# A change to a kernel

A Trainium2 kernel in raw Bass. Each change is traced through the code before it is run; then its result is given, and at the end why.

## The inputs

From the reference program:

~~~python
D_MODEL = 1024
BATCH = 1
SEQ = 128
DEPTH = 1
DEC_BATCH = 1
DEC_SEQ = 512
PAST_LEN = 256
GRID_W = 64
HEAD_DIM = 64
HEADS_A = 8
KV_HEADS_A = 2
GROUP_A = HEADS_A // KV_HEADS_A
HEADS_B = 4
VDIM_B = 2 * HEAD_DIM
WIDTH_A = HEADS_A * HEAD_DIM
WIDTH_B = HEADS_B * VDIM_B
N_EXPERTS = 16
EXPERT_DIM = 1024
CAPACITY_FACTOR = 2
Q_BLOCK = 128
ROPE_THETA = 10000.0
EPS = 1e-6
SPLIT_SIZES = (HEADS_A * HEAD_DIM, KV_HEADS_A * HEAD_DIM, KV_HEADS_A * HEAD_DIM,
               HEADS_B * 2 * HEAD_DIM, HEADS_B * 2 * HEAD_DIM, HEADS_B * VDIM_B,
               D_MODEL, D_MODEL)
IN_WIDTH = sum(SPLIT_SIZES)
kernel_name = 'hybrid_diffusion_gqa_diffattn_ecmoe_step'
~~~

The reference program's inputs, by name, type and shape:

~~~text
x_prompt: float32 [1, 128, 1024]
x_sample: float32 [1, 512, 1024]
cache_attn_k: float32 [1, 1, 256, 2, 64]
cache_attn_v: float32 [1, 1, 256, 2, 64]
cache_diff_k: float32 [1, 1, 256, 4, 2, 64]
cache_diff_v: float32 [1, 1, 256, 4, 128]
c: float32 [1, 1024]
c_ctx: float32 [1024]
w_mod: float32 [1, 1024, 6144]
b_mod: float32 [1, 6144]
g_attn_norm: float32 [1, 1024]
g_ffn_norm: float32 [1, 1024]
w_in: float32 [1, 1024, 4352]
g_q_norm: float32 [1, 64]
g_k_norm: float32 [1, 64]
lambda_q1: float32 [1, 4, 64]
lambda_k1: float32 [1, 4, 64]
lambda_q2: float32 [1, 4, 64]
lambda_k2: float32 [1, 4, 64]
g_diff_norm: float32 [1, 128]
w_branch_a: float32 [1, 512, 1024]
w_branch_b: float32 [1, 512, 1024]
w_out: float32 [1, 1024, 1024]
w_router: float32 [1, 1024, 16]
w_exp_gate: float32 [1, 16, 1024, 1024]
w_exp_up: float32 [1, 16, 1024, 1024]
w_exp_down: float32 [1, 16, 1024, 1024]
g_final: float32 [1024]
~~~

## The kernel

This version passes the check below. Parts that the changes do not touch are left out, as marked.

~~~python
from contextlib import ExitStack
import concourse.bass as bass
from concourse import mybir
F32 = mybir.dt.float32
F32R = mybir.dt.float32r
U32 = mybir.dt.uint32
ALU = mybir.AluOpType
ACT = mybir.ActivationFunctionType
AX = mybir.AxisListType
P = 128
D = 1024
KD = D // P
LAT, CTX = 512, 128
TOK = LAT + CTX
NT = TOK // P
NTL = LAT // P
PAST = 256
HD = 64
HA, KVA = 8, 2
HB = 4
MAPS = HA + 2 * HB
KMAPS = KVA + 2 * HB
KEYS = PAST + TOK
KT = KEYS // P
KTL = (PAST + LAT) // P
NE = 16
CAPL, CAPC = 2 * LAT // NE, 2 * CTX // NE
# ... lines 28 to 30 left out
NW = 512
CH = 2048
HALF = CH // 2
NRAW, NHL = 4, 6
ESLOT = 20
SETS = 3
# ... lines 37 to 39 left out
GEMMS = [("qa", 512, 8), ("qb", 512, 8), ("kv", 256, 8), ("kb", 512, 8), ("vb", 512, 8),
# ... lines 41 to 66 left out
def gemm_half(j, hh):
    return 2 * CHUNK["gemm", j, hh // 2] + hh % 2
# ... lines 69 to 71 left out
HALVES_B = gemm_half(5, 0)
SPLITS = [h for h in range(DENSE_HALVES) if STREAM[h // 2][0] == "gemm"]
SPLIT_OF = {h: n for n, h in enumerate(SPLITS)}
# ... lines 75 to 85 left out
MOD_COUNT = {e: 5 + n for n, e in enumerate(MOD_TURNS)}
# ... lines 87 to 97 left out
FIRST_CHUNK = {b: 4 * n for n, b in enumerate(EXPERT_BLOCKS)}
HEAD = [h for p in range(HA // 2) for h in (p, p + HA // 2)] + list(range(HA, MAPS))
# ... lines 100 to 141 stand in the diff
T_SELM, T_SELP = 1098, 1100
T_W = 1104
# ... lines 144 to 170 left out
def build(nc, x_prompt, x_sample, cache_attn_k, cache_attn_v, cache_diff_k, cache_diff_v, c, c_ctx,
# ... lines 172 to 175 left out
    ctx = ExitStack()
    with ctx:
        def sb(name, shape, dt=F32):
            return ctx.enter_context(nc.sbuf_tensor(name, shape, dt))
        def sem(name):
            return ctx.enter_context(nc.semaphore(name))
# ... lines 182 to 194 left out
        row_inv = sb("row_inv", [P, 8])
# ... lines 196 to 199 left out
        rows = sb("rows", [P, SETS, NE], U32)
# ... lines 201 to 205 left out
        def at(name, offset, shape, dt=F32):
            size = 4
            for n in shape[1:]:
                size *= n
            assert offset + size <= room, (name, offset + size, room)
            return nc.alloc_sbuf_tensor_at(name, shape, dt, offset=base + offset)
        NCH = len(STREAM)
        ident = tab[:, T_ID:T_ID + P]
# ... lines 214 to 216 left out
        one = tab[:, T_ONES:T_ONES + 1]
        RING = 151584
# ... lines 219 to 225 left out
        va_n = at("va_n", 76800, [P, KT, P])
        vb_n = at("vb_n", 83968, [P, KT, HB * P])
        x_n = at("x_n", 98304, [P, NT, D])
        q_n = at("q_n", 98304, [P, NT, MAPS, HD])
        T0 = 118784
# ... lines 231 to 238 left out
        k_n = at("k_n", T0 + 8192, [P, 2, KMAPS, 2, HD])
        k_ctx = at("k_ctx", T0 + 18432, [P, KMAPS, HD])
        vec = at("vec", T0 + 8192, [81, P])
        lam_w = at("lam_w", T0 + 8704, [P, 4, HB, HD])
# ... lines 243 to 256 stand in the diff
        yt_lo = at("yt_lo", 61440, [P, 8, TOK], F32R)
        mt_hi = at("mt_hi", 81920, [P, KD, TOK], F32R)
        mt_lo = at("mt_lo", 102400, [P, KD, TOK], F32R)
# ... lines 260 to 275 left out
        count = at("count", 5120, [NE, TOK])
# ... lines 277 to 298 left out
        early = [at(f"early{n}", o, [P, CH]) for n, o in enumerate((73728, 133120))]
# ... lines 300 to 314 left out
        y_lq = at("y_lq", 10240, [P, 2, 256])
        g_fin_q = at("g_fin_q", 12288, [P, 256])
# ... lines 317 to 322 stand in the diff
        x1_quarters = x1_dram.rearrange("t (q n) -> (t q) n", q=4)
        x2_quarters = x2_dram.rearrange("t g n -> (t g) n")
        ps = ctx.enter_context(nc.psum_tensor("ps", [P, 8 * 512], F32))
        def bank(b, lo=0, hi=512, rows=slice(None)):
            return ps[rows, 512 * b + lo:512 * b + hi]
# ... lines 328 to 335 left out
        s_ss = sem("s_ss"); s_rs = sem("s_rs"); s_xn = sem("s_xn"); s_xt = sem("s_xt")
        s_hth = sem("s_hth"); s_htl = sem("s_htl"); s_spill = sem("s_spill"); s_refill = sem("s_refill")
        s_acc = sem("s_acc"); s_free_d = sem("s_free_d"); s_free_a = sem("s_free_a")
        s_qsq = sem("s_qsq"); s_qss = sem("s_qss"); s_qrs = sem("s_qrs"); s_vah = sem("s_vah")
# ... lines 340 to 349 stand in the diff
        s_graw = [sem(f"s_graw{n}") for n in range(4)]; s_gacc = sem("s_gacc"); s_gate2 = sem("s_gate2")
        s_gb = sem("s_gb"); s_xr = sem("s_xr")
        s_x1 = sem("s_x1"); s_rawf = sem("s_rawf"); s_x1out = sem("s_x1out"); s_ss2 = sem("s_ss2"); s_rs2 = sem("s_rs2")
        s_xf = sem("s_xf"); s_x2t = sem("s_x2t"); s_x0 = sem("s_x0")
# ... lines 354 to 356 left out
        s_quarter = sem("s_quarter"); s_affp = sem("s_affp"); s_x2out = sem("s_x2out")
        s_xgd = [sem("s_xgd0"), sem("s_xgd1")]; s_xgt = sem("s_xgt"); s_xe = sem("s_xe"); s_xe0 = sem("s_xe0"); s_xt0 = sem("s_xt0"); s_xg0 = [sem(f"s_xg0{v}") for v in range(SETS)]
        s_silu2 = sem("s_silu2"); s_hm = sem("s_hm"); s_ht2 = sem("s_ht2")
        s_front = sem("s_front"); s_xl2 = sem("s_xrows"); s_last = sem("s_last"); s_lss = sem("s_lss")
# ... lines 361 to 367 stand in the diff
        def rope(eng, x, heads, t, tmp):
            cos = tab2[:, T_COS - T_KEPT + 64 * t:T_COS - T_KEPT + 64 * t + 64]
            sin = tab2[:, T_SIN - T_KEPT + 64 * t:T_SIN - T_KEPT + 64 * t + 64]
            n = heads * HD
# ... lines 372 to 382 left out
        for kind, j, q in STREAM:
# ... lines 384 to 390 left out
            name, n, kt = GEMMS[j]
            if name in W_IN_COL:
                per = CH // n
# ... lines 394 to 411 left out
        def raw_half(tensor, h):
            cols = slice((h % 2) * HALF, (h % 2 + 1) * HALF)
# ... lines 414 to 422 left out
        def split_hi(act, h):
            if h % 2 == 0:
                if h // 2 == FIRST:
                    act.wait_ge(s_rawf, 16)
                else:
                    act.wait_ge(s_raw[(h // 2) % NRAW], raw_count[h // 2])
            n = SPLIT_OF[h]
            if n >= NHL:
                act.wait_ge(s_half, SPLITS[n - NHL] + 1)
            act.activation(w_hi[:, n % NHL, :], raw_half(raw, h), ACT.Copy).then_inc(s_hi, 1)
        def split_lo(dve, h):
            n = SPLIT_OF[h]
            dve.wait_ge(s_hi, n + 1)
            dve.tensor_tensor(raw_half(raw_lo, h), raw_half(raw, h), w_hi[:, n % NHL, :].bitcast(F32), ALU.subtract)\
               .then_inc(s_lo, 1)
        def key_maps(group):
            kind, _, g = group
# ... lines 440 to 474 stand in the diff
            if t < NT - 1:
                eng.wait_ge(s_acc, (NT - 1) * j + t + 1)
            else:
                eng.wait_ge(s_half, gemm_half(j, halves_of(j) - 1) + 1)
# ... lines 479 to 492 left out
        def _(sp):
# ... lines 494 to 498 left out
            for n in LOADS:
                parts = chunks[n]
                if n == CHUNK["gemm", 14, 1]:
                    sp.wait_ge(s_half, gemm_half(11, 3) + 1)
# ... lines 503 to 526 stand in the diff
                    continue
                if n >= NRAW:
                    last_use = n - NRAW if n - NRAW != FIRST else n - 2 * NRAW
                    sp.wait_ge(s_half, 2 * last_use + 2)
                for rows, src in parts:
                    k = src.shape[1]
                    if STREAM[n][0] == "part":
                        dst = raw[rows, n % NRAW, :].rearrange("p (k s n) -> p k s n", k=k, s=2)
# ... lines 535 to 589 left out
            for t in range(NTL):
                sp.wait_ge(s_fy, t + 2)
# ... lines 592 to 598 stand in the diff
            return h.rearrange("p (c j a) -> p c j a", j=2, a=32)
        def pairs_of(b):
            return b.rearrange("p (c a j) -> p c j a", j=2, a=32)
        @block.tensor
        def _(pe):
            def product(j, stat_hi, stat_lo, after_half=None, before_half=None, before_tile=None):
                nh = halves_of(j)
                _, n, kt = GEMMS[j]
                per = HALF // n
                for hh in range(0 if j else 3, nh):
                    h = gemm_half(j, hh)
                    if before_half and (j, hh) != (5, 0):
                        before_half(hh)
# ... lines 612 to 619 stand in the diff
                        after_half(0)
                        continue
                    for t in range(NT):
# ... lines 623 to 629 left out
                        for kk in range(per):
                            k = per * hh + kk
                            first, last = k == 0, k == kt - 1
# ... lines 633 to 739 left out
            def hth(k, tt):
                return ht[:, HT_HI[k], tt]
            def htl(k, tt):
                return ht[:, HT_LO[k], tt]
# ... lines 744 to 750 stand in the diff
                elif u == "ctx":
                    pe.wait_ge(s_free_a, 2 * NT)
                else:
# ... lines 754 to 760 stand in the diff
                    sources = [k_cache[:, x, :, :] for x in key_maps(group)]
                else:
                    sources = [k_n[:, u - 1, x, :, :] for x in key_maps(group)]
                for i, src in enumerate(sources):
                    mm = pe.transpose(bank(6 + n % 2, i * P, (i + 1) * P), src.rearrange("p a d -> p (a d)"), ident)
                mm.then_inc(s_ktr, 1)
# ... lines 767 to 793 left out
            first_step(3).then_inc(s_half, 4 // 2)
            first_step(4)
            first_step(5).then_inc(s_half, 1)
# ... lines 797 to 830 stand in the diff
                        rows = slice(HD * f, HD * f + HD)
                        mm = pe.matmul(bank(b + f, 0, KEY_PAIRS * P), q_t[rows, m % 4, tt], keys_t[rows, x, :],
                                       start=True, stop=True)
                else:
# ... lines 835 to 879 stand in the diff
                hi, lo = hi_half(h, NW)[:, k, :], lo_half(h, NW)[:, k, :]
                for t in tiles:
                    b, tt = bank(product_bank(5, t)), slice(t * P, (t + 1) * P)
                    pe.matmul(b, hth(k, tt), hi, start=(k == 0), stop=False)
# ... lines 884 to 933 stand in the diff
                  .then_inc(s_yms, 1)
# ... lines 935 to 962 left out
            for j in range(5, 15):
                name = GN[j]
                def before_tile(hh, t):
# ... lines 966 to 970 left out
                        turn(TURNS[j, hh, t])
# ... lines 972 to 978 stand in the diff
                    if j in (6, 8):
                        pe.wait_ge(s_yl, 4 if j == 6 else 8)
                    o = 0 if name[1] == "a" else 4
                    product(j, lambda k, tt: yt_hi[:, o + k, tt], lambda k, tt: yt_lo[:, o + k, tt],
# ... lines 983 to 1088 left out
        def _(act):
# ... lines 1090 to 1094 left out
            end_b = HALVES_B
# ... lines 1096 to 1119 left out
            act.dma_start(ht_dram.bitcast(F32), ht[:, 0:SPILLED, :].bitcast(F32)).then_inc(s_spill, 16)
            def key_copy(group):
# ... lines 1122 to 1127 stand in the diff
                    maps = key_maps(group)
                    dst = keys_t[:, maps[0]:maps[-1] + 1, u * P:(u + 1) * P]
                act.activation(dst, bank(6 + n % 2, 0, dst.shape[1] * P).rearrange("p (m c) -> p m c", c=P), ACT.Copy)\
                   .then_inc(s_kev, 1)
            def lead(j, stop, begin=0):
                for hh in range(begin, halves_of(j)):
                    h = gemm_half(j, hh) + 2
                    if h < stop:
                        split_hi(act, h)
# ... lines 1137 to 1160 left out
            lead(2, end_b)
            for t in range(NT):
                square_of(2, t, P)
# ... lines 1164 to 1178 stand in the diff
                    if hh == 3:
# ... lines 1180 to 1238 stand in the diff
                act.activation(y_sq[:, h % 2, :], y_t[:, 4 + h, :], ACT.Square).then_inc(s_ysq, 1)
            def mean_of_head(h):
# ... lines 1241 to 1377 left out
        def _(dve):
# ... lines 1379 to 1453 left out
            def lead(j, stop, begin=0):
                for hh in range(begin, halves_of(j)):
                    h = gemm_half(j, hh) + 2
                    if h < stop:
                        split_lo(dve, h)
# ... lines 1459 to 1522 left out
            dve.wait_ge(s_half, HALVES_B)
            def row_max(s):
                _, t = UNITS[s]
# ... lines 1526 to 1572 stand in the diff
                dve.tensor_tensor(yt_lo[:, i, :], y_t[:, i, :], yt_hi[:, i, :].bitcast(F32), ALU.subtract)\
                   .then_inc(s_yl, 1)
# ... lines 1575 to 1609 left out
            def residual_of(j, t):
                cols = slice((j - 13) * NW, (j - 12) * NW)
# ... lines 1612 to 1879 left out
        def _(pool):
# ... lines 1881 to 1938 left out
                pool.sem_inc(s_kan, 1)
            pool.wait_ge(s_free_a, 2 * NT)
# ... lines 1941 to 1947 stand in the diff
                cols, o = KTL * P if t < NTL else P, 2 * i % 8
                a, b = prob_row(2 * i)[:, 0:cols], prob_row(2 * i + 1)[:, 0:cols]
                g = 2 * HB + p - PLAIN
                pool.wait_ge(s_inv, i + 1)
                if p < PLAIN:
# ... lines 1953 to 1961 stand in the diff
            pool.wait_ge(s_half, gemm_half(12, 1) + 1)
# ... lines 1963 to 2057 left out
def kernel(**inputs):
# ... lines 2059 to 2064 left out
    for name in _INS:
        a = _np.ascontiguousarray(inputs[name])
        arrays[f"in_{name}_dram"] = a
        args.append(nc.dram_tensor(f"in_{name}_dram", a.shape, _mybir.dt.from_np(a.dtype), kind="ExternalInput").ap())
    a = table_of_constants()
    arrays["in_constants_dram"] = a
    args.append(nc.dram_tensor("in_constants_dram", a.shape, _mybir.dt.float32, kind="ExternalInput").ap())
    for i, shape in enumerate(_OUTS):
        args.append(nc.dram_tensor(f"out_{i}_dram", shape, _mybir.dt.float32, kind="ExternalOutput").ap())
# ... lines 2074 to 2076 left out
~~~

## The check

Each version is built for the chip and then run in the instruction-level simulator with its race detector on. The run must end, and the outputs must be finite and agree with the reference within bounds. A version can fail by a data race, a semaphore race, a deadlock, NaN or inf, wrong values, a read of memory that it has not written, or a refusal by the build. The simulator fills memory that was never written with NaN and refuses most reads of bytes that still belong to an earlier tile.

## Change 1, to the kernel above

~~~diff
--- before.py
+++ after.py
@@ -100,42 +100,27 @@
 PAIRS = MAPS // 2
 UNITS = [(2 * p + i, t) for p in range(PAIRS) for t in range(NT) for i in range(2)]
 U_LAST = {m: max(s for s, u in enumerate(UNITS) if u[0] == m) for m in range(MAPS)}
-LAG = 2
-PREP = {m: max(-1, NT * (m // 2) - 4 + m % 2) for m in range(MAPS)}
-QUERY_SLOTS = {PREP[m] for m in range(2, MAPS)}
 PUS = [(p, t) for p in range(PAIRS) for t in range(NT)]
 PLAIN = PAIRS - HB
-BLOCKS = [(p, b) for p in range(PAIRS) for b in range(3)]
-BLK_OF = {i: BLOCKS.index((p, min(t // 2, 2))) for i, (p, t) in enumerate(PUS)}
-BLK_END = {BLK_OF[i]: i for i in range(len(PUS))}
-SLOTS = len(PUS) + LAG + 3
-PIECES, Q_PIECES, P_PIECES = [], {}, {}
-for _i in range(-1, SLOTS):
-    for _m in range(MAPS):
-        if PREP[_m] == _i:
-            Q_PIECES[_m] = []
-            for _part in range(2):
-                Q_PIECES[_m].append(len(PIECES))
-                PIECES.append(("q", _m, _part))
-    if 0 <= _i - LAG < len(PUS):
-        _p, _t = PUS[_i - LAG]
-        P_PIECES[_i - LAG] = []
-        _tiles = range((KTL if _t < NTL else 1) * (2 if _p < PLAIN else 1))
-        for _o in range(0, len(_tiles), 4):
-            P_PIECES[_i - LAG].append(len(PIECES))
-            PIECES.append(("dve" if _o == 8 else "act", _i - LAG, _tiles[_o:_o + 4]))
+VALUE_PARTS = 3
+TURNED = []
+for _p, _t in PUS:
+    TURNED.append((TURNED[-1] if TURNED else 0) + (2 if _p < PLAIN else 1))
+KB, KBL = KEYS // 32, (PAST + LAT) // 32
 HT_HI = [2 * (KD - 1 - _k) for _k in range(KD)]
 HT_LO = [2 * (KD - 1 - _k) + 1 for _k in range(KD)]
-SPILLED = 3
-def pieces_before(kind, n):
-    return sum(1 for p in PIECES[:n + 1] if p[0] == kind)
+SPILLED = 10
 KEY_PAIRS = 3
 V_TILE = [0, 2, 3, 1, 4, 5]
-KEY_GROUPS = [("a", 0, 0), ("b", 0, 0), ("b", 0, 1), ("a", 1, 0), ("a", 2, 0), ("a", "ctx", 0), ("b", "ctx", 0),
-              ("b", 1, 0), ("b", 1, 1), ("b", 2, 0), ("b", 2, 1)]
+KEY_GROUPS = [("a", 0, 0), ("b", 0, 0), ("b", 0, 1), ("q", 0, 0), ("q", 1, 0), ("a", 1, 0), ("q", 2, 0), ("a", 2, 0),
+              ("q", 3, 0), ("q", 0, 1), ("a", "ctx", 0), ("q", 4, 0), ("q", 5, 0), ("q", 6, 0), ("q", 7, 0), ("q", 4, 1),
+              ("b", "ctx", 0), ("b", 1, 0), ("b", 1, 1), ("b", 2, 0), ("b", 2, 1)]
 KEY_AT = {_e: _n for _n, _e in enumerate(KEY_GROUPS)}
-KB_KEYS = {1: ("a", 1, 0), 2: ("a", 2, 0), 3: ("a", "ctx", 0)}
-VB_KEYS = {(2, 1): ("b", "ctx", 0), (2, 4): ("b", 1, 0), (3, 0): ("b", 1, 1), (3, 1): ("b", 2, 0), (3, 2): ("b", 2, 1)}
+Q_GROUPS = [_e for _e in KEY_GROUPS if _e[0] == "q"]
+KB_KEYS = {0: [("q", 0, 0), ("q", 1, 0)], 1: [("a", 1, 0), ("q", 2, 0)], 2: [("a", 2, 0), ("q", 3, 0)],
+           3: [("q", 0, 1), ("a", "ctx", 0)]}
+VB_KEYS = {(0, 0): ("q", 4, 0), (0, 3): ("q", 5, 0), (1, 1): ("q", 6, 0), (1, 3): ("q", 7, 0), (2, 0): ("q", 4, 1),
+           (2, 1): ("b", "ctx", 0), (2, 4): ("b", 1, 0), (3, 0): ("b", 1, 1), (3, 1): ("b", 2, 0), (3, 2): ("b", 2, 1)}
 T_ID, T_IOTA, T_SLAT, T_SCTX, T_EPS, T_NH, T_ONES = 0, 128, 192, 193, 194, 195, 196
 T_KEPT = 200
 T_SB, T_MEAN, T_COS, T_SIN = 202, 458, 586, 842
@@ -243,14 +228,13 @@
         k_raw = at("k_raw", T0 + 20992, [P, 2, KMAPS, HD])
         k_cache = at("k_cache", 71680, [P, KMAPS, 2, HD])
         tab2 = at("tab2", T0 + 29184, [P, T_W - T_KEPT])
-        probs = [at(f"probs{n}", o, [P, KTL * P]) for n, o in enumerate((0, 69120, 72192, 3072, T0 + 20992, T0 + 24064))]
+        probs = [at(f"probs{n}", 98304 + 3072 * n, [P, KTL * P]) for n in range(6)]
         q_t = at("q_t", 58880, [P, 4, TOK])
-        q_first = at("q_first", T0, [P, NT, 2, HD])
-        q_second = at("q_second", 80384, [P, NT, 2, HD])
+        q_stage = at("q_stage", 58880, [P, 4, LAT])
+        v_rep = [at("v_rep0", 69120, [P, KB, P]), at("v_rep1", 83968, [P, KB, P])]
+        p_t = [at("p_t0", RING + 8192, [P, 2, NTL, KBL, 32]), at("p_t1", 0, [P, 2, NTL, KBL, 32])]
+        p_ctx = at("p_ctx", T0 + 27136, [P, 2, 2, KB - KBL, 32])
         y_t = at("y_t", T0, [P, 8, TOK])
-        p_t = at("p_t", RING + 8192, [P, 2, 2 * KTL, 2 * P])
-        p_ctx = at("p_ctx", T0 + 27136, [P, 2, P])
-        q_third = at("q_third", T0 + 17920, [P, NT, 2, HD])
         y_sq = at("y_sq", 102400, [P, 2, TOK])
         y_rms = at("y_rms", 107520, [P, 2, TOK])
         yt_hi = at("yt_hi", 40960, [P, 8, TOK], F32R)
@@ -317,6 +301,8 @@
         quad_sum = at("quad_sum", 13312, [P, 4, 32])
         sq_lq = at("sq_lq", 13824, [P, 256])
         ht_dram = nc.dram_tensor("ht_dram", [P, SPILLED, TOK], F32R).ap()
+        q_dram = nc.dram_tensor("q_dram", [MAPS, HD, TOK], F32).ap()
+        v_dram = nc.dram_tensor("v_dram", [KEYS, 1 + HB, P], F32).ap()
         x1_dram = nc.dram_tensor("x1_dram", [TOK, D], F32).ap()
         x2_dram = nc.dram_tensor("x2_dram", [TOK + CAPC, 4, QROW], F32).ap()
         mods_dram = nc.dram_tensor("mods_dram", [D, 4], F32).ap()
@@ -340,10 +326,10 @@
         s_dve = sem("s_dve"); s_pool = sem("s_pool");
         s_qn = sem("s_qn"); s_kan = sem("s_kan"); s_ktr = sem("s_ktr"); s_kev = sem("s_kev")
         s_kc = sem("s_kc"); s_kpair = sem("s_kpair"); s_vc = sem("s_vc"); s_vac = sem("s_vac")
-        s_qt = sem("s_qt")
+        s_qt = sem("s_qt"); s_qst = sem("s_qst"); s_vst = sem("s_vst"); s_vrep = sem("s_vrep")
         s_sc = sem("s_sc"); s_max = sem("s_max"); s_exp = sem("s_exp");
         s_nrm = sem("s_nrm"); s_inv = sem("s_inv"); s_second = sem("s_second"); s_comb = sem("s_comb"); s_ptr = sem("s_ptr")
-        s_ph = sem("s_ph"); s_pl = sem("s_pl"); s_pv = sem("s_pv"); s_oev = sem("s_oev");
+        s_pv = sem("s_pv"); s_oev = sem("s_oev");
         s_ysq = sem("s_ysq"); s_yms = sem("s_yms"); s_yn = sem("s_yn")
         s_yh = sem("s_yh"); s_yl = sem("s_yl")
         s_mrg = sem("s_mrg"); s_mtr = sem("s_mtr"); s_mth = sem("s_mth"); s_mtl = sem("s_mtl")
@@ -361,7 +347,7 @@
         s_lrs = sem("s_lrs"); s_lout = sem("s_lout")
         s_fss = sem("s_fss"); s_frs = sem("s_frs"); s_fy = sem("s_fy")
         s_out = sem("s_out"); s_kout = sem("s_kout"); s_htf = sem("s_htf"); s_kn = sem("s_kn")
-        s_q2 = [sem("s_q2a"), sem("s_q2b")]; s_yme = sem("s_yme");
+        s_yme = sem("s_yme");
         block = ctx.enter_context(nc.Block())
         def gain(eng, x, heads, which):
             return eng.tensor_tensor(x, x, g_qk[:, which, :].unsqueeze(1).broadcast_to([P, heads, HD]), ALU.mult)
@@ -440,35 +426,20 @@
             return range(KVA) if kind == "a" else range(KVA + 4 * g, KVA + 4 * g + 4)
         def own_keys(t, a, b):
             return k_n[:, t % 2, a:b, t // 2, :] if t < NTL else k_ctx[:, a:b, :]
-        def two_of(m):
-            return q_second if m % 2 else q_third if m else q_first
         def key_map(m):
             return HEAD[m] // (HA // KVA) if m < HA else KVA + m - HA
         def prob_row(s):
             return probs[s % 6]
-        def turn_bank(n, cols):
-            return bank(4 + n % 3, 0, cols)
-        def prob_part(i, n):
-            _, t = PUS[i]
-            tiles = PIECES[n][2]
-            src = turn_bank(n, len(tiles) * P).rearrange("p (b c) -> p b c", c=P)
-            if t == NTL:
-                return p_ctx[:, 0:len(tiles), :], src
-            o = (t % 2) * P
-            return p_t[:, t // 2, tiles[0]:tiles[-1] + 1, o:o + P], src
-        def query_part(dst, m, part):
-            n = Q_PIECES[m][part]
-            cols = slice(0, LAT) if part == 0 else slice(LAT, TOK)
-            return dst[:, m % 4, cols], turn_bank(n, cols.stop - cols.start)
-        def prob_buffer_free(eng, s):
-            u = s - 6
-            i = u // 2
+        def wait_turned(eng, s):
+            i = s // 2
             if PUS[i][0] < PLAIN:
-                eng.wait_ge(s_ptr, P_PIECES[i][-1 if u % 2 else len(P_PIECES[i]) // 2] + 1)
-            elif u % 2:
-                eng.wait_ge(s_comb, i - PLAIN * NT + 1)
+                eng.wait_ge(s_ptr, TURNED[i] - 1 + s % 2)
             else:
-                eng.wait_ge(s_ptr, P_PIECES[i][-1] + 1)
+                eng.wait_ge(s_ptr, TURNED[i])
+        def values_of(p):
+            return (p + 1) % 2 if p >= PLAIN else 0
+        def values_loaded(p):
+            return 64 * (1 if p < PLAIN else p - PLAIN + 2)
         def product_bank(j, t):
             return (NT * j + t - (1 if j >= 5 else 0)) % NB6
         def wait_product(eng, j, t):
@@ -503,24 +474,52 @@
                     for q in range(4):
                         gate_chunk(q)
                 if n == HALVES_B // 2 + 3:
-                    for m in range(MAPS):
-                        if m == 0:
-                            sp.wait_ge(s_qn, NT)
-                            sp.wait_ge(s_qss, 2 * NT)
-                        elif m > 1:
-                            if m == 2:
-                                sp.wait_ge(s_half, HALVES_B)
-                                sp.wait_ge(s_kout, 32)
-                            sp.wait_ge(s_ptr, Q_PIECES[m - 2][-1] + 1)
-                        if m == HA:
-                            sp.wait_ge(s_qn, NT + NTL)
-                            sp.wait_ge(s_free_a, NT)
-                        for v in range(2):
-                            sp.dma_start(two_of(m)[:, :, v, :], q_n[:, :, HEAD[m], :]).then_inc(s_q2[m % 2], 16)
+                    def load_query(m):
+                        if m >= 4:
+                            sp.wait_ge(s_sc, U_LAST[m - 4] + 1)
+                        if m % 2 == 0 and m:
+                            sp.wait_ge(s_qt, 32 * m)
+                        for f in range(2):
+                            sp.dma_start(q_t[HD * f:HD * f + HD, m % 4, :], q_dram[HEAD[m]]).then_inc(s_qt, 16)
+                    def store_values(src, h):
+                        n = src.shape[2] // P
+                        for tile, at_tile, count in ((0, 0, 1), (1, 3, 1), (2, 1, 2), (4, 4, 3)):
+                            dst = v_dram[at_tile * P:(at_tile + count) * P, h:h + n, :]
+                            sp.dma_start(dst.rearrange("(t p) h n -> p t (h n)", p=P), src[:, tile:tile + count, :])\
+                              .then_inc(s_vst, 16)
+                    def load_values(p):
+                        h = 1 + p - PLAIN if p >= PLAIN else 0
+                        if p:
+                            sp.wait_ge(s_vrep, values_loaded(p) - 64)
+                        for a in range(4):
+                            sp.dma_start(v_rep[values_of(p)][32 * a:32 * a + 32, :, :],
+                                         v_dram[:, h, :].rearrange("(b c) n -> c b n", c=32)).then_inc(s_vrep, 16)
+                    sp.wait_ge(s_vah, NT)
+                    sp.wait_ge(s_vac, 16)
+                    store_values(va_n, 0)
+                    sp.wait_ge(s_qst, 16 * len(Q_GROUPS))
+                    for m in range(4):
+                        load_query(m)
+                    sp.wait_ge(s_vst, 64)
+                    sp.wait_ge(s_kout, 48)
+                    sp.wait_ge(s_kev, 3)
+                    load_values(0)
+                    sp.wait_ge(s_free_a, 3 * NT)
+                    sp.wait_ge(s_vc, 16)
+                    store_values(vb_n, 1)
+                    sp.wait_ge(s_vst, 128)
+                    sp.wait_ge(s_out, 16)
+                    load_values(PLAIN)
+                    for p in range(2, PAIRS):
+                        load_query(2 * p)
+                        load_query(2 * p + 1)
+                        if PLAIN < p:
+                            sp.wait_ge(s_pv, p - 1)
+                            load_values(p)
                     sp.wait_ge(s_spill, 16)
-                    sp.wait_ge(s_ptr, len(PIECES))
+                    sp.wait_ge(s_pv, PAIRS - 1)
                     sp.dma_start(ht[:, 0:SPILLED, :].bitcast(F32), ht_dram.bitcast(F32)).then_inc(s_refill, 16)
-                    sp.wait_ge(s_pv, len(BLOCKS))
+                    sp.wait_ge(s_pv, PAIRS)
                 if n == FIRST:
                     (rows, src), = parts
                     sp.dma_start(raw_first.rearrange("p (k n) -> p k n", k=src.shape[1]), src).then_inc(s_rawf, 16)
@@ -592,7 +591,7 @@
                 sp.dma_start(ys[t], x_f[:, t, :]).then_inc(s_yout, 16)
             sp.wait_ge(s_yout, 16 * NTL)
             sp.wait_ge(s_lout, 48)
-            sp.wait_ge(s_out, 32)
+            sp.wait_ge(s_out, 16)
         def expert_raw(c):
             return 16 * (c // ESLOT + 1)
         def paired_of(h):
@@ -612,8 +611,7 @@
                     pe.wait_ge(s_lo, SPLIT_OF[h] + 1)
                     hi, lo = hi_half(h, n), lo_half(h, n)
                     if (j, hh) == (5, 0):
-                        pe.wait_ge(s_ph, pieces_before("act", len(PIECES) - 1))
-                        pe.wait_ge(s_pl, pieces_before("dve", len(PIECES) - 1))
+                        pe.wait_ge(s_oev, PAIRS)
                         first_gates(0, (NT - 1,))
                         before_half(0)
                         first_gates(1, range(NT)).then_inc(s_half, 1)
@@ -744,7 +742,11 @@
             def turn_keys(group):
                 n = KEY_AT[group]
                 kind, u, g = group
-                if u == 0:
+                if kind == "q":
+                    pe.wait_ge(s_qn, NT if u < 4 else NT + NTL)
+                    if u >= 4 and g:
+                        pe.wait_ge(s_free_a, NT)
+                elif u == 0:
                     pe.wait_ge(s_kpair, 2)
                 elif kind == "a":
                     pe.wait_ge(s_kan, NT if u == "ctx" else u + 2)
@@ -754,7 +756,11 @@
                     pe.wait_ge(s_kn, u + 2)
                 if n >= 2:
                     pe.wait_ge(s_kev, n - 1)
-                if u == "ctx":
+                if kind == "q" and g:
+                    sources = [q_n[:, NTL, 2 * j:2 * j + 2, :] for j in range(u, u + 4)]
+                elif kind == "q":
+                    sources = [q_n[:, t, 2 * u:2 * u + 2, :] for t in range(NTL)]
+                elif u == "ctx":
                     maps = range(KVA) if kind == "a" else range(KVA, KMAPS)
                     sources = [k_ctx[:, x:x + 2, :] for x in maps[::2]]
                 elif u == 0:
@@ -797,34 +803,16 @@
             product(0, hth, htl, before_half=lambda hh: pe.wait_ge(s_htl, 2 * hh + 2))
             product(1, hth, htl, cached_keys)
             product(2, hth, htl)
-            product(3, hth, htl, lambda hh: turn_keys(KB_KEYS[hh]) if hh in KB_KEYS else None)
+            product(3, hth, htl, lambda hh: [turn_keys(group) for group in KB_KEYS[hh]])
             product(4, hth, htl, before_tile=lambda hh, t: turn_keys(VB_KEYS[hh, t]) if (hh, t) in VB_KEYS else None)
-            def piece_bank_free(n):
-                if n < 3:
-                    pe.wait_ge(s_kev, len(KEY_GROUPS))
-                elif PIECES[n - 3][0] == "act":
-                    pe.wait_ge(s_ph, pieces_before("act", n - 3))
-                elif PIECES[n - 3][0] == "dve":
-                    pe.wait_ge(s_pl, pieces_before("dve", n - 3))
-                else:
-                    pe.wait_ge(s_qt, pieces_before("q", n - 3))
-            def turn_queries(m):
-                pe.wait_ge(s_q2[m % 2], 32 * (m // 2 + 1))
-                for part in range(2):
-                    n = Q_PIECES[m][part]
-                    piece_bank_free(n)
-                    for v, t in enumerate(range(NTL) if part == 0 else (NTL,)):
-                        mm = pe.transpose(bank(4 + n % 3, v * P, (v + 1) * P),
-                                          two_of(m)[:, t, :, :].rearrange("p a d -> p (a d)"), ident)
-                    mm.then_inc(s_ptr, 1)
             def scores(s):
                 m, t = UNITS[s]
                 x = key_map(m)
-                if t in (0, NTL):
-                    pe.wait_ge(s_qt, pieces_before("q", Q_PIECES[m][t // NTL]))
+                if t == 0:
+                    pe.wait_ge(s_qt, 64 * (m // 2 + 1))
                 if s >= 2:
                     pe.wait_ge(s_exp, s - 1)
-                b = 2 * (s % 2)
+                b = 2 * ((s + 1) % 2)
                 tt = slice(t * P, (t + 1) * P)
                 if t < NTL:
                     for f in range(2):
@@ -835,45 +823,29 @@
                     rows = slice(HD * (x % 2), HD * (x % 2) + HD)
                     mm = pe.matmul(bank(b, 0, P), q_t[rows, m % 4, tt], keys_c[rows, x // 2, :], start=True, stop=True)
                 mm.then_inc(s_sc, 1)
-            def turn_probs(i, pieces):
-                for n in pieces:
-                    p, t = PUS[i]
-                    per = KTL if t < NTL else 1
-                    tiles = PIECES[n][2]
-                    if p >= PLAIN:
-                        pe.wait_ge(s_comb, i - PLAIN * NT + 1)
-                    else:
-                        pe.wait_ge(s_nrm, i + 1)
-                        if tiles[-1] >= per:
-                            pe.wait_ge(s_second, i + 1)
-                    piece_bank_free(n)
-                    for b, x in enumerate(tiles):
-                        kt = x % per
-                        mm = pe.transpose(bank(4 + n % 3, b * P, (b + 1) * P),
-                                          prob_row(2 * i + x // per)[:, kt * P:(kt + 1) * P], ident)
-                    mm.then_inc(s_ptr, 1)
-            def values(blk, kts):
-                p, b = BLOCKS[blk]
-                n = 2 * P if b < 2 else P
-                if kts[0] in (0, KTL):
-                    last = P_PIECES[BLK_END[blk]][-1]
-                    pe.wait_ge(s_ph, pieces_before("act", last))
-                    if pieces_before("dve", last):
-                        pe.wait_ge(s_pl, pieces_before("dve", last))
-                    if blk:
-                        pe.wait_ge(s_oev, blk)
-                for kt in kts:
-                    flags = {"start": kt in (0, KTL), "stop": kt in (KTL - 1, KTL)}
-                    if p < PLAIN:
-                        for v in range(2):
-                            rows = slice(v * HD, (v + 1) * HD)
-                            mm = pe.matmul(bank(7, 0, n, rows), va_n[:, V_TILE[kt] if kt < KTL else kt, rows],
-                                           p_t[:, b, v * KTL + kt, :] if b < 2 else p_ctx[:, v, :], **flags)
-                    else:
-                        h = p - PLAIN
-                        mm = pe.matmul(bank(7, 0, n), vb_n[:, V_TILE[kt] if kt < KTL else kt, h * P:(h + 1) * P],
-                                       p_t[:, b, kt, :] if b < 2 else p_ctx[:, 0, :], **flags)
-                if kts[-1] in (KTL - 1, KTL):
+            def values(p, part):
+                w, pt = v_rep[values_of(p)], p_t[(p + 1) % 2]
+                heads = 2 if p < PLAIN else 1
+                if part == 0:
+                    pe.wait_ge(s_vrep, values_loaded(p))
+                    pe.wait_ge(s_ptr, TURNED[NT * p + NTL - 1])
+                    if p:
+                        pe.wait_ge(s_oev, p)
+                n = KBL // VALUE_PARTS
+                for b in range(part * n, part * n + n):
+                    for a in range(4):
+                        for v in range(heads):
+                            rows, cols = slice(32 * a, 32 * a + 32), slice(P // heads * v, P // heads * (v + 1))
+                            mm = pe.matmul(bank(4 + a, 0, P, cols), w[rows, b, cols], pt[rows, v, :, b, :], start=(b == 0),
+                                           stop=(b == KBL - 1))
+                if part == VALUE_PARTS - 1:
+                    pe.wait_ge(s_ptr, TURNED[NT * p + NTL])
+                    for b in range(KBL, KB):
+                        for a in range(4):
+                            for v in range(heads):
+                                rows, cols = slice(32 * a, 32 * a + 32), slice(P // heads * v, P // heads * (v + 1))
+                                mm = pe.matmul(bank(4 + a, P, P + 32, cols), w[rows, b, cols], p_ctx[rows, (p + 1) % 2, v, b - KBL, :],
+                                               start=(b == KBL), stop=(b == KB - 1))
                     mm.then_inc(s_pv, 1)
             def first_gates(k, tiles):
                 h = gemm_half(5, 0)
@@ -884,50 +856,32 @@
                     pe.matmul(b, hth(k, tt), lo, start=False, stop=False)
                     mm = pe.matmul(b, htl(k, tt), hi, start=False, stop=False)
                 return mm
-            pe.wait_ge(s_vac, 16)
-            pe.wait_ge(s_vah, NT)
+            pe.wait_ge(s_kev, len(KEY_GROUPS))
             pe.wait_ge(s_free_a, 3 * NT - 1)
-            turn_queries(0)
-            turn_queries(1)
             scores(0)
+            pe.wait_ge(s_free_a, 3 * NT)
             scores(1)
-            for i in range(SLOTS):
-                for m in range(2, MAPS):
-                    if PREP[m] == i:
-                        turn_queries(m)
-                if i == PLAIN * NT:
-                    pe.wait_ge(s_vc, 16)
-                    pe.wait_ge(s_free_a, 3 * NT)
-                pieces = P_PIECES[i - LAG] if 0 <= i - LAG < len(PUS) else []
-                early = 1 if i in QUERY_SLOTS else len(pieces)
-                turn_probs(i - LAG, pieces[:early])
-                if i < LAG:
+            for i in range(len(PUS)):
+                if i < 2:
                     for _ in range(2):
                         pe.matmul(bank(7, 0, KEY_PAIRS * P), q_t[:, 0, 0:P], keys_t[:, 0, :], start=True, stop=True)
                 if i + 1 < len(PUS):
                     scores(2 * i + 2)
                     scores(2 * i + 3)
-                turn_probs(i - LAG, pieces[early:])
-                if i == len(PUS) - 1:
-                    pe.wait_ge(s_exp, len(UNITS))
-                    pe.wait_ge(s_lo, SPLIT_OF[gemm_half(5, 0)] + 1)
-                    first_gates(0, (0, 1))
-                elif i in (len(PUS), len(PUS) + 1):
-                    first_gates(0, (i - len(PUS) + 2,))
-                for blk, e in BLK_END.items():
-                    if BLOCKS[blk][1] < 2 and e + LAG + 1 == i:
-                        values(blk, (0, 1, 2))
-                    if BLOCKS[blk][1] < 2 and e + LAG + 2 == i:
-                        values(blk, (3, 4, 5))
-                    if BLOCKS[blk][1] == 2 and e + LAG + 2 == i:
-                        values(blk, (KTL,))
+                p, t = PUS[i]
+                if p and t < VALUE_PARTS:
+                    values(p - 1, t)
+            pe.wait_ge(s_exp, len(UNITS))
+            pe.wait_ge(s_lo, SPLIT_OF[gemm_half(5, 0)] + 1)
+            first_gates(0, range(NTL))
+            for part in range(VALUE_PARTS):
+                values(PAIRS - 1, part)
             def head_mean(h):
                 pe.wait_ge(s_ysq, h + 1)
                 if h:
                     pe.wait_ge(s_yme, 2 * h)
                 else:
-                    pe.wait_ge(s_oev, len(BLOCKS))
-                    pe.wait_ge(s_ph, pieces_before("act", len(PIECES) - 1))
+                    pe.wait_ge(s_oev, PAIRS)
                 mean = tab2[:, T_MEAN - T_KEPT:T_MEAN - T_KEPT + P]
                 pe.matmul(bank(6), mean, y_sq[:, h % 2, 0:512], start=True, stop=True)
                 pe.matmul(bank(7, 0, TOK - 512), mean, y_sq[:, h % 2, 512:TOK], start=True, stop=True)\
@@ -972,7 +926,7 @@
                     if j == 13 and hh == 2:
                         pe.wait_ge(s_mtl, NT + t + 1)
                 if j == 5:
-                    product(j, hth, htl, after_half=head_mean, before_half=lambda hh: pe.wait_ge(s_refill, 16) if hh == 3 else None)
+                    product(j, hth, htl, after_half=head_mean, before_half=lambda hh: pe.wait_ge(s_refill, 16) if hh == 1 else None)
                 elif name[0] == "g":
                     product(j, hth, htl, before_tile=before_tile)
                 elif name[0] == "w":
@@ -1122,6 +1076,19 @@
                 kind, u, g = group
                 n = KEY_AT[group]
                 act.wait_ge(s_ktr, n + 1)
+                if kind == "q":
+                    g4 = Q_GROUPS.index(group)
+                    act.activation(q_stage[:, g4 % 4, :], bank(6 + n % 2), ACT.Copy).then_inc(s_kev, 1)
+                    act.wait_ge(s_kev, n + 1)
+                    if g4:
+                        act.wait_ge(s_qst, 16 * g4)
+                    if g:
+                        dst = q_dram[2 * u:2 * u + 8, :, LAT:TOK].rearrange("(j m) d n -> (m d) j n", m=2)
+                        act.dma_start(dst, q_stage[:, g4 % 4, :].rearrange("p (j n) -> p j n", j=4)).then_inc(s_qst, 16)
+                    else:
+                        dst = q_dram[2 * u:2 * u + 2, :, 0:LAT].rearrange("m d n -> (m d) n")
+                        act.dma_start(dst, q_stage[:, g4 % 4, :]).then_inc(s_qst, 16)
+                    return
                 if u == "ctx":
                     dst = keys_c[:, 0:1, :] if kind == "a" else keys_c[:, 1:, :]
                 else:
@@ -1164,15 +1131,18 @@
                 act.activation(va_n[:, 2 + t, :], bank(product_bank(2, t), P, 2 * P), ACT.Copy).then_inc(s_vah, 1)
             for hh in range(4):
                 split_hi(act, gemm_half(3, hh) + 2)
-                if hh in KB_KEYS and hh < 3:
-                    key_copy(KB_KEYS[hh])
+                for group in KB_KEYS[hh][:1] if hh == 3 else KB_KEYS[hh]:
+                    key_copy(group)
             for t in range(NT):
                 wait_product(act, 3, t)
                 act.activation(own_keys(t, KVA, KMAPS), bank(product_bank(3, t)).rearrange("p (m c) -> p m c", c=HD),
                                ACT.Copy).then_inc(s_free_a, 1)
-            key_copy(KB_KEYS[3])
-            lead(4, end_b + 2)
-            for hh in (2, 3):
+            key_copy(KB_KEYS[3][1])
+            for hh in range(4):
+                if hh < 3:
+                    split_hi(act, gemm_half(4, hh) + 2)
+                if hh == 2:
+                    split_hi(act, gemm_half(4, 3) + 2)
                 for t in range(NT):
                     if (hh, t) in VB_KEYS:
                         key_copy(VB_KEYS[hh, t])
@@ -1180,59 +1150,35 @@
                         wait_product(act, 4, t)
                         act.activation(vb_n[:, 2 + t, :], bank(product_bank(4, t)), ACT.Copy).then_inc(s_free_a, 1)
             act.wait_ge(s_half, HALVES_B)
-            act.wait_ge(s_spill, 16)
-            def query_copy(m):
-                for part, n in enumerate(Q_PIECES[m]):
-                    act.wait_ge(s_ptr, n + 1)
-                    if m >= 4:
-                        act.wait_ge(s_sc, U_LAST[m - 4] + 1)
-                    dst, src = query_part(q_t, m, part)
-                    act.activation(dst, src, ACT.Copy).then_inc(s_qt, 1)
-            def probs_turned(i):
-                for n in P_PIECES[i]:
-                    if PIECES[n][0] != "act":
-                        continue
-                    act.wait_ge(s_ptr, n + 1)
-                    if BLK_OF[i] >= 3:
-                        act.wait_ge(s_pv, BLK_OF[i] - 2)
-                    dst, src = prob_part(i, n)
-                    act.activation(dst, src, ACT.Copy).then_inc(s_ph, 1)
             def exponent(s):
                 _, t = UNITS[s]
                 act.wait_ge(s_max, s + 1)
                 if s >= 6:
-                    prob_buffer_free(act, s)
+                    wait_turned(act, s - 6)
                 n = KTL * P if t < NTL else P
-                dst, src = prob_row(s)[:, 0:n], bank(2 * (s % 2), 0, n)
+                dst, src = prob_row(s)[:, 0:n], bank(2 * ((s + 1) % 2), 0, n)
                 if t < NTL:
                     dst = dst.rearrange("p (a b) -> p a b", a=2)
-                    src = ps[:, 1024 * (s % 2):1024 * (s % 2) + 1024].rearrange("p (a b) -> p a b", a=2)[:, :, 0:384]
+                    src = ps[:, 1024 * ((s + 1) % 2):1024 * ((s + 1) % 2) + 1024].rearrange("p (a b) -> p a b", a=2)[:, :, 0:384]
                 act.activation(dst, src, ACT.Exp, bias=neg_max[:, s % 8:s % 8 + 1],
                                accum_out=row_sum[:, s % 8:s % 8 + 1]).then_inc(s_exp, 1)
-            def output_block(blk):
-                p, b = BLOCKS[blk]
-                n = 2 * P if b < 2 else P
-                act.wait_ge(s_pv, blk + 1)
-                if blk == 0:
-                    act.wait_ge(s_kout, 32)
-                act.activation(y_t[:, p, 2 * P * b:2 * P * b + n], bank(7, 0, n), ACT.Copy).then_inc(s_oev, 1)
-            query_copy(0)
-            query_copy(1)
-            for i in range(SLOTS):
-                if i < len(PUS):
-                    exponent(2 * i)
-                    exponent(2 * i + 1)
-                for blk, e in BLK_END.items():
-                    if e + LAG + 3 == i:
-                        output_block(blk)
-                for m in range(2, MAPS):
-                    if PREP[m] == i:
-                        query_copy(m)
-                if 0 <= i - LAG < len(PUS):
-                    probs_turned(i - LAG)
-            act.wait_ge(s_pv, len(BLOCKS))
+            def output_block(p):
+                act.wait_ge(s_pv, p + 1)
+                if p == 0:
+                    act.wait_ge(s_kout, 48)
+                four = ps[:, 4 * 512:].rearrange("p (a n) -> p a n", a=4)
+                act.activation(y_t[:, p, 0:LAT].rearrange("p (t a r) -> p a t r", a=4, r=32),
+                               four[:, :, 0:P].rearrange("p a (t r) -> p a t r", r=32), ACT.Copy)
+                act.activation(y_t[:, p, LAT:TOK].rearrange("p (a r) -> p a r", r=32), four[:, :, P:P + 32], ACT.Copy)\
+                   .then_inc(s_oev, 1)
+            for i, (p, t) in enumerate(PUS):
+                exponent(2 * i)
+                exponent(2 * i + 1)
+                if p and t == VALUE_PARTS:
+                    output_block(p - 1)
+            output_block(PAIRS - 1)
             split_hi(act, HALVES_B + 2)
-            act.wait_ge(s_oev, len(BLOCKS))
+            act.wait_ge(s_oev, PAIRS)
             def square_of_head(h):
                 if h >= 2:
                     act.wait_ge(s_yms, h - 1)
@@ -1526,47 +1472,49 @@
                 dve.wait_ge(s_sc, s + 1)
                 nm = neg_max[:, s % 8:s % 8 + 1]
                 if t < NTL:
-                    src = ps[:, 1024 * (s % 2):1024 * (s % 2) + 1024].rearrange("p (a b) -> p a b", a=2)
+                    src = ps[:, 1024 * ((s + 1) % 2):1024 * ((s + 1) % 2) + 1024].rearrange("p (a b) -> p a b", a=2)
                     dve.tensor_reduce(nm, src[:, :, 0:384], AX.XY, ALU.max, negate=True).then_inc(s_max, 1)
                 else:
-                    dve.tensor_reduce(nm, bank(2 * (s % 2), 0, P), AX.X, ALU.max, negate=True).then_inc(s_max, 1)
+                    dve.tensor_reduce(nm, bank(2 * ((s + 1) % 2), 0, P), AX.X, ALU.max, negate=True).then_inc(s_max, 1)
             def inverse_sums(i):
                 o = 2 * i % 8
                 dve.wait_ge(s_exp, 2 * i + 2)
                 dve.reciprocal(row_inv[:, o:o + 2], row_sum[:, o:o + 2]).then_inc(s_inv, 1)
-            def combine(i):
+            def turn_probs(s):
+                i, v = s // 2, s % 2
                 p, t = PUS[i]
-                cols, o = KTL * P if t < NTL else P, 2 * i % 8
-                a, b = prob_row(2 * i)[:, 0:cols], prob_row(2 * i + 1)[:, 0:cols]
                 if p >= PLAIN:
+                    if v:
+                        return
+                    dve.wait_ge(s_comb, i - PLAIN * NT + 1)
+                elif v:
                     dve.wait_ge(s_second, i + 1)
-                    dve.scalar_tensor_tensor(a, a, row_inv[:, o:o + 1], b, ALU.mult, ALU.subtract).then_inc(s_comb, 1)
-            def probs_turned(i):
-                for n in P_PIECES[i]:
-                    if PIECES[n][0] != "dve":
-                        continue
-                    dve.wait_ge(s_ptr, n + 1)
-                    if BLK_OF[i] >= 3:
-                        dve.wait_ge(s_pv, BLK_OF[i] - 2)
-                    dst, src = prob_part(i, n)
-                    dve.tensor_copy(dst, src).then_inc(s_pl, 1)
+                else:
+                    dve.wait_ge(s_nrm, i + 1)
+                if p >= 2:
+                    dve.wait_ge(s_pv, p - 1)
+                if t < NTL:
+                    dst, n = p_t[(p + 1) % 2][:, v, t, :, :], KTL * P
+                else:
+                    dst, n = p_ctx[:, (p + 1) % 2, v, :, :], P
+                dve.transpose(dst.rearrange("p b r -> p (b r)"), prob_row(s)[:, 0:n]).then_inc(s_ptr, 1)
+            dve.wait_ge(s_spill, 16)
             row_max(0)
             row_max(1)
-            for i in range(SLOTS):
-                if 1 <= i <= len(PUS):
-                    inverse_sums(i - 1)
-                if 0 <= i - LAG < len(PUS) and i not in QUERY_SLOTS:
-                    probs_turned(i - LAG)
+            for i in range(len(PUS)):
                 if i + 1 < len(PUS):
                     row_max(2 * i + 2)
-                if 1 <= i <= len(PUS):
-                    combine(i - 1)
+                inverse_sums(i)
+                if i:
+                    turn_probs(2 * i - 2)
                 if i + 1 < len(PUS):
                     row_max(2 * i + 3)
-                if 0 <= i - LAG < len(PUS) and i in QUERY_SLOTS:
-                    probs_turned(i - LAG)
-            dve.wait_ge(s_out, 32)
-            dve.wait_ge(s_pv, len(BLOCKS))
+                if i:
+                    turn_probs(2 * i - 1)
+            turn_probs(len(UNITS) - 2)
+            turn_probs(len(UNITS) - 1)
+            dve.wait_ge(s_out, 16)
+            dve.wait_ge(s_pv, PAIRS)
             split_lo(dve, HALVES_B + 2)
             def head_lo(i):
                 dve.wait_ge(s_yh, i + 1)
@@ -1941,7 +1889,7 @@
             pool.dma_start(new_attn_k[0, 0], k_ctx[:, 0:KVA, :]).then_inc(s_kout, 16)
             pool.dma_start(new_diff_k[0, 0].rearrange("p h i d -> p (h i d)"),
                            k_ctx[:, KVA:, :].rearrange("p m d -> p (m d)")).then_inc(s_kout, 16)
-            pool.dma_start(new_attn_v[0, 0].rearrange("p h d -> p (h d)"), va_n[:, 2 + NTL, :]).then_inc(s_out, 16)
+            pool.dma_start(new_attn_v[0, 0].rearrange("p h d -> p (h d)"), va_n[:, 2 + NTL, :]).then_inc(s_kout, 16)
             pool.wait_ge(s_free_a, 3 * NT)
             pool.dma_start(new_diff_v[0, 0].rearrange("p h d -> p (h d)"), vb_n[:, 2 + NTL, :]).then_inc(s_out, 16)
             for i, (p, t) in enumerate(PUS):
@@ -1953,9 +1901,13 @@
                     pool.tensor_scalar(a, a, row_inv[:, o:o + 1], one, ALU.mult, ALU.mult).then_inc(s_nrm, 1)
                     pool.tensor_scalar(b, b, row_inv[:, o + 1:o + 2], one, ALU.mult, ALU.mult).then_inc(s_second, 1)
                 else:
+                    pool.tensor_scalar(a, a, row_inv[:, o:o + 1], one, ALU.mult, ALU.mult).then_inc(s_nrm, 1)
                     pool.tensor_scalar(b, b, row_inv[:, o + 1:o + 2], lam[:, g:g + 1], ALU.mult, ALU.mult)\
                         .then_inc(s_second, 1)
-            pool.wait_ge(s_kout, 32)
+                    pool.wait_ge(s_nrm, i + 1)
+                    pool.wait_ge(s_second, i + 1)
+                    pool.tensor_tensor(a, a, b, ALU.subtract).then_inc(s_comb, 1)
+            pool.wait_ge(s_kout, 48)
             pool.wait_ge(s_half, gemm_half(11, 3) + 1)
             for v in range(2):
                 pool.dma_start(gate1[:, v, :], b_mod[:, 2 * D:3 * D].to_broadcast([P, D])).then_inc(s_gb, 16)
~~~

### Trace

1. Hunks in order.
- Schedule tables: `PIECES`, `LAG`, `BLOCKS` go; `VALUE_PARTS`, `TURNED`, `KB`=28 and `KBL`=24 come. `SPILLED` goes from 3 to 10. `KEY_GROUPS` gains ten "q" groups, 21 in all.
- Buffers: `probs` moves to 98304; `q_stage` and `v_rep` are new; `p_t` becomes two buffers; `p_ctx` grows; `q_first`, `q_second`, `q_third` go.
- `q_dram` and `v_dram` are new. `s_qst`, `s_vst`, `s_vrep` come; `s_ph`, `s_pl`, `s_q2` go.
- Helpers: `wait_turned`, `values_of`, `values_loaded`.
- SP: queries and values go through DRAM, and the refill moves.
- PE: `turn_keys` handles "q"; scores use banks `2*((s+1)%2)`; values use banks 4 to 7 in 32-row tiles; refill is awaited at `hh == 1`.
- ACT: q staging, split order, `output_block` per pair.
- DVE: `turn_probs` by `dve.transpose`; `combine` goes to Pool.
- Pool: `new_attn_v` counts on `s_kout`; a `tensor_tensor` subtract is added.

2. Do the new buffers overlap live bytes? `p_t0` is 2·4·24·32·4 = 24576 bytes at RING+8192, the old `p_t` span exactly. `p_t1` is 0 to 24576 and the spill covers 10·2560 = 25600. `p_ctx` is 2048 bytes from T0+27136, ending at T0+29184, where `tab2` starts. `v_rep0` is 69120 to 83456, over `k_cache` and `va_n`. `v_rep1` is 83968 to 98304, exactly `vb_n`. `probs` is 98304 to 116736, inside `q_n`. Each overlap needs an ordering.

3. Is `ht` safely parked under `p_t1`? DVE waits `s_half` HALVES_B, so products 0 to 4 have finished reading, then `dve.wait_ge(s_spill, 16)` before the first transpose. The gate matmuls of half 0 read k=0 and 1, `ht` indices 15 down to 12, not spilled. Half 1 reads k=2 (10, 11) and k=3 (8, 9, spilled), so the refill is needed at hh 1, and that is where it is awaited. The refill waits `s_pv` 7; `p_t1` serves pairs 0, 2, 4, 6, and pair 6 is the seventh. The waits before the spill DMA are left out; if the `ht` tiles are made in ascending k, the old indices 0 to 2 included the last ones made.

4. Are queries complete and correctly laid out? Group ("q", u, 0) transposes maps 2u and 2u+1 for four tiles, giving partitions (m d) and 512 columns; the DMA writes `q_dram[2u:2u+2, :, 0:LAT]`. Group ("q", u, 1) has four sources j = u..u+3, and the destination view `"(j m) d n -> (m d) j n"` matches. `load_query` reads `HEAD[m]` into both halves, as before. PE waits `s_qn` NT, then NT+NTL, then `s_free_a` NT, the conditions the old loads used. Staging slot g4%4: group 4 overwrites slot 0; group 3's DMA had already waited `s_qst` 48, so group 0 has left. `q_t` shares these bytes, and `load_query(0)` waits 160 = 16·10. Whether other bytes at 58880 are live during product 3 depends on left-out lines.

5. Can the q groups deadlock? In product 3, PE turns q00 and q10 after half 0; ACT copies them after the split for two halves ahead. In product 4, group 11 needs `s_kev` 10 (group 9, copied before the own keys), and group 13 needs 12 (group 11, copied in hh 0). ACT issues gemm 4's four splits at hh 0, 1, 2, 2, each at least two halves ahead of use in hh 0 to 2, and the last for HALVES_B+1. No printed cycle appears. The placement of the `s_qn` increments is left out, so a normalisation sitting behind DVE's gemm 4 splits cannot be excluded.

6. Are value rows in the keys' order? Keys run cache 0, latent 0, 1, cache 1, latent 2, 3 (`V_TILE` 0,2,3,1,4,5). `store_values` sends tile 0 to 0, 1 to 3, 2 and 3 to 1 and 2, 4 to 6 to 4 to 6: the same. `v_rep` holds v[32b+c] at partition 32a+c. The Trainium skill says the DVE transposes 32×32 blocks independently, so `p_t` holds prob[query 32a+r, key 32b+c] at partition 32a+c. Bank 4+a sums over b, and `output_block` writes column 128t+32a+r. Consistent; context blocks 24 to 27 map likewise.

7. Do row tiles collide in PSUM? Different `a` use different banks; the two heads of one `a` write partitions 0–63 and 64–127. The context group starts after the latent group stopped; the Trainium skill's PSUM page says `first_mm` clears bits, not data, so the latent sums survive. ACT reads after `s_pv`, and the next pair waits `s_oev`. Bank 2 (scores 0) held product 4 tile 0, freed by `3*NT-1`; bank 0 held tile 4, and `scores(1)` waits 3·NT. The final `first_gates` over banks 0 to 3 waits all `s_exp`; tile 4 on bank 4 waits `s_oev`.

8. Are the value loads ordered? `load_values(0)` waits `s_vst` 64 (store read `va_n`), `s_kout` 48 (three Pool DMAs, the only ones printed) and `s_kev` 3 (cached keys read). `load_values(4)` waits 128 and `s_out` 16. Pair 5 goes to buffer 0 after `s_pv` 4; pair 6 to buffer 1 after 5; pair 7 to buffer 0 after 6. PE waits 64, 128, 192, 256, 320, and each load waits the preceding total, so no increments mix. `s_qt` likewise: even m waits 32·m.

9. Does the attention loop run? At DVE iteration i, `row_max(2i+2)` needs `exponent(2i)`, which needs pair i-3 turned, done at iteration i-2. At i=5, PE `values(0,0)` needs pair 3 turned, DVE iteration 4. At i=7, part 2 needs pair 4, iteration 5. ACT copies at i=8 after `s_pv` 1. Pair 2's first transpose, iteration 11, needs `s_pv` 1, given at i=7. SP loads pair 5's queries before blocking on `s_pv` 4. The tail, i=39, has `turn_probs(78)` after the loop, then values 7. No cycle.

10. Are the slots of `probs`, `row_sum` and `row_inv` reused safely? Plain pair i has `TURNED[i]` = 2(i+1); the even unit waits one less. Differential pairs wait for the one transpose after `s_comb`. Pool waits `s_nrm` and `s_second` before its subtract, so the cores' shares are ordered. `row_inv` at i follows `s_exp` 2i+2, implying pair i-3 turned, past the slot's old reader i-4. `b` is read by the subtract before `s_comb`.

11. Is the unsignalled first ACTIVATE in `output_block` covered? The second one carries `s_oev`; the Trainium skill calls ScalarE's queue strict FIFO, and the second follows the first on that engine. Operands have three free dims and fp32 source. Later `y_sq` over `probs` and `yt_lo` over `v_rep0` come after `s_oev` and `s_pv` 8.

12. Weighing: no printed line shows a fault. The riskiest new access is `load_values` writing `v_rep0` over `va_n` and `k_cache`, closed by `sp.wait_ge(s_vst, 64)`, `sp.wait_ge(s_kout, 48)` and `sp.wait_ge(s_kev, 3)`. What remains is the left-out `s_qn` placement and the earlier tenants of 58880. The forecast is a pass.

Verdict before the run: it passes the check (chance of passing: 77 in 100).

### Result

The version passed the check. It also gave the right result on a Trainium2 chip.

## Why change 1 passed

A near version failed with a data race:

~~~text
PsumBankConflict: PSUM bank conflict (core 0): Activation READ(ps) and the earlier PE WRITE(ps) both use PSUM bank 0, partitions 0-31, and nothing orders them: the earlier instruction is PE instruction #785 and engine Activation is only synchronized with PE instructions through #784.
Prior Instruction I-1708 :  PE Matmult wait:S[s_qt]>=64 out=[dt.float32@ps_set:[[4096, 128], [1, 384]]] in=[dt.float32@keys_t_53_set:[[3840, 64], [1, 384]], dt.float32@q_t_82_set:[[2560, 64], [1, 128]]] start_tensor_calc=True stop_tensor_calc=True tile_size=(64, 128) tile_position=(0, 0) 
[cut]
~~~

From that version to this one (the hunks that bear on the fault; 7 others are left out):

~~~diff
--- before.py
+++ after.py
@@ -813,5 +813,5 @@
                 if s >= 2:
                     pe.wait_ge(s_exp, s - 1)
-                b = 2 * (s % 2)
+                b = 2 * ((s + 1) % 2)
                 tt = slice(t * P, (t + 1) * P)
                 if t < NTL:
@@ -860,4 +860,5 @@
             pe.wait_ge(s_free_a, 3 * NT - 1)
             scores(0)
+            pe.wait_ge(s_free_a, 3 * NT)
             scores(1)
             for i in range(len(PUS)):
@@ -865,6 +866,4 @@
                     for _ in range(2):
                         pe.matmul(bank(7, 0, KEY_PAIRS * P), q_t[:, 0, 0:P], keys_t[:, 0, :], start=True, stop=True)
-                if i == 2:
-                    pe.wait_ge(s_free_a, 3 * NT)
                 if i + 1 < len(PUS):
                     scores(2 * i + 2)
@@ -1158,8 +1157,8 @@
                     wait_turned(act, s - 6)
                 n = KTL * P if t < NTL else P
-                dst, src = prob_row(s)[:, 0:n], bank(2 * (s % 2), 0, n)
+                dst, src = prob_row(s)[:, 0:n], bank(2 * ((s + 1) % 2), 0, n)
                 if t < NTL:
                     dst = dst.rearrange("p (a b) -> p a b", a=2)
-                    src = ps[:, 1024 * (s % 2):1024 * (s % 2) + 1024].rearrange("p (a b) -> p a b", a=2)[:, :, 0:384]
+                    src = ps[:, 1024 * ((s + 1) % 2):1024 * ((s + 1) % 2) + 1024].rearrange("p (a b) -> p a b", a=2)[:, :, 0:384]
                 act.activation(dst, src, ACT.Exp, bias=neg_max[:, s % 8:s % 8 + 1],
                                accum_out=row_sum[:, s % 8:s % 8 + 1]).then_inc(s_exp, 1)
@@ -1474,8 +1473,8 @@
                 nm = neg_max[:, s % 8:s % 8 + 1]
                 if t < NTL:
-                    src = ps[:, 1024 * (s % 2):1024 * (s % 2) + 1024].rearrange("p (a b) -> p a b", a=2)
+                    src = ps[:, 1024 * ((s + 1) % 2):1024 * ((s + 1) % 2) + 1024].rearrange("p (a b) -> p a b", a=2)
                     dve.tensor_reduce(nm, src[:, :, 0:384], AX.XY, ALU.max, negate=True).then_inc(s_max, 1)
                 else:
-                    dve.tensor_reduce(nm, bank(2 * (s % 2), 0, P), AX.X, ALU.max, negate=True).then_inc(s_max, 1)
+                    dve.tensor_reduce(nm, bank(2 * ((s + 1) % 2), 0, P), AX.X, ALU.max, negate=True).then_inc(s_max, 1)
             def inverse_sums(i):
                 o = 2 * i % 8
~~~

The easiest place to break was the hand-over of PSUM bank 0 from product 4 to the scores. `(NT * j + t - ...) % NB6` with j=4 and `NB6` taken as 6 (its line is left out) puts tiles 0 to 4 on banks 2, 3, 4, 5, 0. `pe.wait_ge(s_free_a, 3 * NT - 1)` asks for 14 of 15 copies, so tile 4 on bank 0 may still be under ACT's read.

Here `b = 2 * ((s + 1) % 2)` sends `scores(0)` to banks 2 and 3, which held tiles 0 and 1, and `pe.wait_ge(s_free_a, 3 * NT)` stands before `scores(1)` writes bank 0.

The near version had `b = 2 * (s % 2)`, so `scores(0)` wrote bank 0 after only 14, and its full wait came at `if i == 2:`. The message names PE instruction #785, a matmul waiting on `S[s_qt]>=64`, from `keys_t` and `q_t` into bank 0. The Activation read is not printed in full; it is likely the `vb_n` copy of tile 4.

The PSUM page gives the rule: two engines on one bank and quadrant at once collide, reads included. `exponent` and `row_max` changed bank with the scores, so reader and writer agree.

The trace in hindsight. The forecast was right. Step 7 decided it: "freed by `3*NT-1`; bank 0 held tile 4, and `scores(1)` waits 3·NT" is exactly the hand-over the near version broke. It left unsaid that `scores(0)` also writes bank 3, where tile 1 lay; 14 covers that too. Step 4's "the conditions the old loads used" passes over the old `sp.wait_ge(s_qss, 2 * NT)`, which the diff removes. Step 12 ranked `load_values` as the riskiest access, whereas the near run failed at the score banks.

Step 7 used the unprinted value of `NB6`. Step 3's order of making `ht`, step 4's earlier bytes at 58880 and step 5's `s_qn` placement rested on left-out lines; the pass settles these for the checked run, and the chip's right result shows that one run came out right.

To carry over. When a change moves the first use of PSUM banks after a product whose last tile is still being copied out, map each tile to its bank and check that the wait before each new write counts the copy of the tile that held that bank.
